# A change to a kernel

A Trainium2 kernel in Tile for eight cores. Each change is traced through the code before it is run; then its result is given, and at the end why.

## The inputs

From the reference program:

~~~python
D_MODEL = 1024
BATCH = 1
SEQ = 1024
DEPTH = 2
MEM_LEN = 256
BRANCH_WIDTH = D_MODEL // 2
N_BRANCH = 3
DA_QK_DIM = 64
DA_V_DIM = 2 * DA_QK_DIM
DA_WIDTH = BRANCH_WIDTH
DA_HEADS = DA_WIDTH // DA_V_DIM
DA_QK_WIDTH = 2 * DA_HEADS * DA_QK_DIM
RW_HEAD = 64
RW_WIDTH = BRANCH_WIDTH
RW_HEADS = RW_WIDTH // RW_HEAD
RW_DECAY_LORA = 64
RW_AAA_LORA = 64
RW_SHIFT_WIDTH = 3 * RW_WIDTH + RW_DECAY_LORA + RW_AAA_LORA
MU_SPLITS = (RW_WIDTH, 2 * RW_WIDTH, 3 * RW_WIDTH, 3 * RW_WIDTH + RW_DECAY_LORA)
CA_HEADS = 4
CA_WIDTH = BRANCH_WIDTH
CA_HEAD_DIM = CA_WIDTH // CA_HEADS
ROPE_THETA = 500000.0
ROPE_FRAC = 4
Q_BLOCK = 128
NORM_EPS = 1e-6
GN_EPS = 64e-5
IN_SIZES = (
    DA_QK_WIDTH, DA_QK_WIDTH, DA_WIDTH, DA_WIDTH,
    RW_WIDTH, RW_WIDTH, RW_WIDTH, RW_DECAY_LORA, RW_AAA_LORA,
    RW_WIDTH,
    CA_WIDTH, CA_WIDTH,
    N_BRANCH * D_MODEL,
)
IN_WIDTH = sum(IN_SIZES)
IN_SPLITS = tuple(sum(IN_SIZES[:i + 1]) for i in range(len(IN_SIZES) - 1))
def setup_float32(seed: int = 0) -> dict:
    key = jax.random.key(0)
    ks = jax.random.split(key, 24)
    L = DEPTH
    n = lambda k, shape, s: s * jax.random.normal(k, shape, jnp.float32)
    return {
        'x': n(ks[0], (BATCH, SEQ, D_MODEL), 1.0),
        'mem': n(ks[1], (BATCH, MEM_LEN, D_MODEL), 1.0),
        'norm_g': 1.0 + n(ks[2], (L, D_MODEL), 0.05),
        'mem_norm_g': 1.0 + n(ks[3], (L, D_MODEL), 0.05),
        'w_in': n(ks[4], (L, D_MODEL, IN_WIDTH), D_MODEL ** -0.5),
        'w_mem_kv': n(ks[5], (L, D_MODEL, 2 * CA_WIDTH), D_MODEL ** -0.5),
        'da_q_norm': 1.0 + n(ks[6], (L, DA_QK_DIM), 0.05),
        'da_k_norm': 1.0 + n(ks[7], (L, DA_QK_DIM), 0.05),
        'da_lambda': n(ks[8], (L, 4, DA_QK_DIM), 0.1),
        'da_subln': 1.0 + n(ks[9], (L, DA_V_DIM), 0.05),
        'rw_mu': jax.random.uniform(ks[10], (L, RW_SHIFT_WIDTH), jnp.float32),
        'rw_w0': -3.0 + n(ks[11], (L, RW_WIDTH), 1.0),
        'rw_w_up': n(ks[12], (L, RW_DECAY_LORA, RW_WIDTH), 0.1),
        'rw_a0': n(ks[13], (L, RW_WIDTH), 0.1),
        'rw_a_up': n(ks[14], (L, RW_AAA_LORA, RW_WIDTH), RW_AAA_LORA ** -0.5),
        'rw_k_k': 0.85 + n(ks[15], (L, RW_WIDTH), 0.05),
        'rw_k_a': 1.0 + n(ks[16], (L, RW_WIDTH), 0.05),
        'rw_r_k': n(ks[17], (L, RW_HEADS, RW_HEAD), 0.1),
        'rw_ln_g': 1.0 + n(ks[18], (L, RW_WIDTH), 0.05),
        'rw_ln_b': n(ks[19], (L, RW_WIDTH), 0.02),
        'ca_q_norm': 1.0 + n(ks[20], (L, CA_HEAD_DIM), 0.05),
        'ca_k_norm': 1.0 + n(ks[21], (L, CA_HEAD_DIM), 0.05),
        'w_branch': n(ks[22], (L, N_BRANCH, BRANCH_WIDTH, D_MODEL), BRANCH_WIDTH ** -0.5),
        'w_out': n(ks[23], (L, D_MODEL, D_MODEL), D_MODEL ** -0.5),
    }
def setup_float32(seed=0):
    import zlib
    import numpy as np
    out = dict(_drawn_inputs(seed))
    spreads = {}
    factors = {'mem_norm_g': 8.0,
     'da_q_norm': 3.146,
     'da_k_norm': 3.028,
     'da_lambda': 3.619,
     'da_subln': 3.262,
     'rw_a0': 3.156,
     'rw_k_k': 3.698,
     'rw_ln_b': 6.058,
     'ca_q_norm': 8.0,
     'ca_k_norm': 8.0}
    for name, (base, spread) in spreads.items():
        noise = np.random.default_rng([zlib.crc32(name.encode()), seed]).standard_normal(out[name].shape)
        drawn = base * np.exp(spread * noise) if base else spread * noise
        out[name] = __import__('jax').numpy.asarray(drawn.astype(out[name].dtype))
    for name, factor in factors.items():
        out[name] = (out[name] * factor).astype(out[name].dtype)
    return out
def setup_inputs():
    return {k: jnp.asarray(v).astype(jnp.bfloat16) for k, v in setup_float32(0).items()}
~~~

## The kernel

This version passes the check below. Parts that the changes do not touch are left out, as marked.

~~~python
import contextlib
import math
import ml_dtypes
import numpy as np
from concourse import bass, mybir
BF = mybir.dt.bfloat16
F32 = mybir.dt.float32
I32 = mybir.dt.int32
F32R = mybir.dt.float32r
AF = mybir.ActivationFunctionType
OP = mybir.AluOpType
AX = mybir.AxisListType
PSUM = bass.MemoryType.PSUM
DBG = [None]
ALL = ("core_a", "core_b", "hbm")
GROUPS = [list(range(8))]
NT = 8
NCH = 5
C = 64
LDC = -0.5 * math.exp(-0.5)
EPS = 1e-6
GN_EPS = 64e-5
# ... lines 23 to 39 left out
    def put(name, a):
        nonlocal off
        a = np.asarray(a, np.float32)
        assert a.shape[0] == 128
        cols[name] = (off, a.shape[1])
        parts.append(a)
        off += a.shape[1]
# ... lines 47 to 50 left out
    same = (p // C) == (f // C)
# ... lines 52 to 78 left out
class Mixer:
    WINDOW, NEED = 3.4, 1.6
    def __init__(self):
        self.now = 0.0
        self.lanes = []
        self.wide = []
    def add(self, gen, at=0.0, bulk=False):
        ln = [gen, self.now + at, bulk]
        self.lanes.append(ln)
        return ln
    def _recent(self):
        self.wide = [w for w in self.wide if w[0] > self.now - self.WINDOW]
        return sum(w[1] for w in self.wide)
    def pump(self, until, only=None):
        while self.now < until:
            if only is not None and only not in self.lanes:
                return
            ready = [ln for ln in self.lanes if ln[1] <= self.now]
            if not ready:
                nxt = min((ln[1] for ln in self.lanes), default=until)
                self.now = min(until, nxt)
                continue
            bulk = [ln for ln in ready if ln[2]]
            rest = [ln for ln in ready if not ln[2]]
            ln = bulk[0] if bulk and (not rest or self._recent() < self.NEED) else rest[0]
            r = next(ln[0], None)
            if r is None:
                self.lanes.remove(ln)
                continue
            cost, sleep = r
            self.now += cost
            if ln[2]:
                self.wide.append((self.now, cost))
            ln[1] = self.now + sleep
    def main(self, gen):
        for cost, gap in gen:
            self.now += cost
            if cost > 1.7:
                self.wide.append((self.now, cost))
            self.pump(self.now + gap)
    def drain(self, ln):
        self.pump(1e9, only=ln)
def kernel(tc, ins, outs):
    nc = tc.nc
    V, S, G, T = nc.vector, nc.scalar, nc.gpsimd, nc.tensor
    dbg = DBG[0] or (lambda n, a: None)
    out = outs[0]
    cst_np, cols, rope_np = _constants()
    cst_d = nc.inline_tensor(cst_np, name="kcst")
    rope_d = nc.inline_tensor(rope_np, name="krope")
    pid = nc.sync.partition_id()
    pida = nc.scalar.partition_id()
    w_in = ins["w_in"]
    mix = Mixer()
    with contextlib.ExitStack() as es:
        one = es.enter_context(tc.sbuf_pool(name="one", bufs=1))
        par = es.enter_context(tc.sbuf_pool(name="par", bufs=2))
        wk = es.enter_context(tc.sbuf_pool(name="wk", bufs=1))
        wch = es.enter_context(tc.sbuf_pool(name="wchp", bufs=NCH))
        sm = es.enter_context(tc.sbuf_pool(name="sm", bufs=2))
        psp = es.enter_context(tc.tile_pool(name="psp", bufs=3, space=PSUM))
        psr = es.enter_context(tc.tile_pool(name="psr", bufs=2, space=PSUM))
        psd = es.enter_context(tc.tile_pool(name="psd", bufs=3, space=PSUM))
        ET = mybir.EngineType
        es.enter_context(tc.manual_schedule(engines={ET.PE, ET.Activation, ET.DVE, ET.SP}))
        def ps_p(dt=F32):
            return psp.tile([128, 512 if dt == F32 else 1024], dt, name="pp")
        def ps_r(dt=F32):
            return psr.tile([128, 512 if dt == F32 else 1024], dt, name="pr")
        def ps_d(dt=F32):
            return psd.tile([128, 512 if dt == F32 else 1024], dt, name="pd")
        ld = nc.sync.dma_start
        lda = nc.scalar.dma_start
        cst = one.tile([128, cst_np.shape[1]], BF, name="cst")
        rope = one.tile([128, 2, NT, 8], F32, name="rope")
        x0 = one.tile([128, 1024], BF, name="x0")
        ld(out=x0[:], in_=ins["x"][0])
        lda(out=cst[:], in_=cst_d[:, :])
        def cc(name):
            o, n = cols[name]
            return cst[:, o : o + n]
        ident = cc("ident")
        ident32 = one.tile([128, 128], F32, name="ident32")
        def bc8(ap2d, n=NT):
            return ap2d.unsqueeze(1).to_broadcast([ap2d.shape[0], n, ap2d.shape[1]])
        def bcl(ap2d, m):
            return ap2d.unsqueeze(2).to_broadcast([ap2d.shape[0], ap2d.shape[1], m])
        def fl(t):
            return t[:].rearrange("p a b -> p (a b)")
        def rsqrt(v, n, scale, eps, tag):
            h = sm.tile([128, n], F32, name="rs_h" + tag)
            y = sm.tile([128, n], F32, name="rs_y" + tag)
            t = sm.tile([128, n], F32, name="rs_t" + tag)
            if eps < 1e-20:
                V.tensor_scalar(h[:], v, -0.5 * scale, -0.5 * eps, OP.mult, OP.min)
            else:
                V.tensor_scalar(h[:], v, -0.5 * scale, -0.5 * eps, OP.mult, OP.add)
            V.tensor_single_scalar(y[:].bitcast(I32), h[:].bitcast(I32), 0x7FFFFFFF, OP.bitwise_and)
            V.tensor_scalar(y[:].bitcast(I32), y[:].bitcast(I32), -0.5, float(0x5F3759DF - (1 << 22)), OP.mult, OP.add)
            for _ in range(3):
                if n == 1:
                    V.tensor_scalar(t[:], y[:], y[:, 0:1], h[:, 0:1], OP.mult, OP.mult)
                else:
                    V.tensor_tensor(t[:], y[:], y[:], OP.mult)
                    V.tensor_tensor(t[:], t[:], h[:], OP.mult)
                V.scalar_tensor_tensor(y[:], t[:], 1.5, y[:], OP.add, OP.mult)
            return y
        def load_params(l, ld, pid):
            q = {}
            def b(name, ap, n):
                t = par.tile([128, n], BF, name="p_" + name)
                ld(out=t[:], in_=ap.partition_broadcast(128))
                q[name] = t
            mu = par.tile([128, 3], BF, name="p_mu")
            G.memset(mu[64:128, 2:3], 0.0)
            ld(out=mu[:, 0:1], in_=ins["rw_mu"][l, 1536:1664].unsqueeze(1))
            for i in range(3):
                src = ins["rw_mu"][l, bass.ds(pid * 64 + 512 * i, 64)].unsqueeze(1)
                ld(out=mu[64 * (i % 2) : 64 * (i % 2) + 64, 1 + i // 2 : 2 + i // 2], in_=src)
            q["mu"] = mu
            up = par.tile([128, 64], BF, name="p_up")
# ... lines 200 to 202 left out
            b0 = par.tile([128, 64], BF, name="p_b0")
# ... lines 204 to 211 left out
            qk = par.tile([128, 128], BF, name="p_qkg")
            ld(out=qk[:, 0:64], in_=ins["da_q_norm"][l].partition_broadcast(128))
            ld(out=qk[:, 64:128], in_=ins["da_k_norm"][l].partition_broadcast(128))
            q["qkg"] = qk
            b("sub", ins["da_subln"][l], 128)
            lam = par.tile([128, 4, 64], BF, name="p_lam")
# ... lines 218 to 220 left out
        def load_ng(l):
            t = par.tile([128, 1024], BF, name="p_ng")
            ld(out=t[:], in_=ins["norm_g"][l].partition_broadcast(128))
            return t
        def cs(dst, l, c0, n):
            ld(out=dst, in_=w_in[l, :, c0 if isinstance(c0, slice) else bass.ds(c0, n)].rearrange("(k p) c -> p k c", p=128))
        def load_rw_w(l):
            rw = one.tile([128, 8, 320], BF, name="w_rw")
            cs(rw[:, :, 0:128], l, slice(3584, 3712), 128)
            for i in range(3):
                cs(rw[:, :, 128 + i * 64 : 192 + i * 64], l, pid * 64 + (2048 + 512 * i), 64)
            return rw
        def load_da_w(l):
            da = one.tile([128, 8, 256], BF, name="w_da")
            cs(da[:, :, 0:64], l, pid * 64, 64)
            cs(da[:, :, 64:128], l, pid * 64 + 512, 64)
            cs(da[:, :, 128:256], l, (pid // 2) * 128 + 1024, 128)
            return da
        order = []
        for l in range(2):
            for n, o in (("zb", 3712), ("za", 1536), ("q", 4224), ("zc", 4736)):
                order.append(((l, n), w_in[l, :, o : o + 512], BF))
            for j in (4, 5, 0, 1, 2, 3):
                order.append(((l, "g", j), w_in[l, :, 5248 + 512 * j : 5760 + 512 * j], BF))
            for n in (2, 0, 1):
                if l == 0 and n == 2:
                    for i in range(2):
                        order.append(((l, "b", n, i), ins["w_branch"][l, n, 256 * i : 256 * i + 256], F32R))
                else:
                    order.append(((l, "b", n, 0), ins["w_branch"][l, n], BF))
            for i in range(2):
                if l == 0:
                    order.append(((l, "o", i), ins["w_out"][l, 512 + 256 * i : 768 + 256 * i], F32R))
                else:
                    order.append(((l, "o", i), ins["w_out"][l, 512 * i : 512 * i + 512], BF))
        keys = [o[0] for o in order]
        loaded = {}
        gate = [None]
        def prefetch(upto):
            while len(loaded) < min(upto, len(order)):
                key, src, dt = order[len(loaded)]
                t = wch.tile([128, 4096 if dt == BF else 2048], dt, name="wch")
                i = (ld if dt == BF else G.dma_start)(
                    out=t[:].rearrange("p (k c) -> p k c", k=src.shape[0] // 128), in_=src.rearrange("(k p) c -> p k c", p=128)
                )
                if gate[0] is not None:
                    tc.add_manual_dep(
                        i.ins, gate[0], mybir.DependencyInfo(mybir.DependencyClass.Sync, mybir.DependencyReason.DATA), reason="after the gather"
                    )
                    gate[0] = None
                loaded[key] = t
        hold = [0]
        def used(key):
            hold[0] = max(hold[0], keys.index(key) + 1 + NCH)
            prefetch(hold[0])
        def norm_and_send(x_ap, ng, l, parts=None):
            junk = wk.tile([128, 1024], BF, name="junk", tag="dsq")
            ssq = sm.tile([128, 2], F32, name="ssq")
            for j in range(2):
                js = slice(j * 512, j * 512 + 512)
                S.activation(junk[:, js], x_ap[:, js], AF.Square, accum_out=ssq[:, j : j + 1])
            s1 = sm.tile([128, 1], F32, name="ssq1")
            V.tensor_tensor(s1[:], ssq[:, 0:1], ssq[:, 1:2], OP.add)
            rn = rsqrt(s1[:], 1, 1.0 / 1024, EPS, "1")
            h = wk.tile([128, 1024], BF, name="h", tag="loT")
            hl = one.tile([128, 8, 128], BF, name="hl")
            for j in range(2):
                js = slice(j * 512, j * 512 + 512)
                V.scalar_tensor_tensor(h[:, js], x_ap[:, js], rn[:, 0:1], ng[:, js], OP.mult, OP.mult)
                pt = ps_p(BF)
                for k in range(4):
                    T.transpose(pt[:, k * 128 : k * 128 + 128], h[:, j * 512 + k * 128 : j * 512 + k * 128 + 128], ident)
                e = S.activation(hl[:, 4 * j : 4 * j + 4, :].rearrange("p a b -> p (a b)"), pt[:, 0:512], AF.Copy)
            hT = one.tile([128, 8, 1032], BF, name="hT")
            V.memset(hT[:, :, 7:8], 0.0)
            view = hT[:, :, 8:1032].rearrange("p k (r t) -> p k r t", r=8)
            with tc.collective(replica_groups=GROUPS, shared_outs=[view], sems=1) as co:
                (recv,) = co.sems
                co.remote_dma_broadcast_einops(view, hl[:], remote_sem=recv, repeat="R p k t -> S p k R t")
                co.wait_inc(recv, 16, acquire=[view])
            gate[0] = e.ins.name
            def low_part():
                h32 = wk.tile([128, 1024], F32, name="h32", tag="qk")
                hlo = wk.tile([128, 1024], BF, name="hlo", tag="rkT")
                for j in range(2):
                    js = slice(j * 512, j * 512 + 512)
                    V.scalar_tensor_tensor(h32[:, js], x_ap[:, js], rn[:, 0:1], ng[:, js], OP.mult, OP.mult)
                    V.tensor_tensor(hlo[:, js], h32[:, js], h[:, js], OP.subtract)
                yield
                ll = one.tile([128, 8, 128], BF, name="ll")
                pt = ps_p(BF)
                for k in range(8):
                    T.transpose(pt[:, k * 128 : k * 128 + 128], hlo[:, k * 128 : k * 128 + 128], ident)
                e = S.activation(fl(ll), pt[:], AF.Copy)
                lo = None
                if l == 0:
                    gate[0] = e.ins.name
                    lo = one.tile([128, 8, 1024], BF, name="lo", tag="allm")
                    lv = lo[:].rearrange("p k (r t) -> p k r t", r=8)
                    with tc.collective(replica_groups=GROUPS, shared_outs=[lv], sems=1) as co:
                        (recv,) = co.sems
                        co.remote_dma_broadcast_einops(lv, ll[:], remote_sem=recv, repeat="R p k t -> S p k R t")
                        co.wait_inc(recv, 16, acquire=[lv])
                yield ll, lo
            return hT, hl, low_part()
        mem = {}
        def mem_load(after):
            lg = (pid // 4)
            hd = (pid % 4)
            memt = wk.tile([128, 2, 1024], BF, name="memt", tag="xf")
            i = ld(out=memt[:], in_=ins["mem"][0].rearrange("(a p) d -> p a d", p=128))
            tc.add_manual_dep(i.ins, after, mybir.DependencyInfo(mybir.DependencyClass.Sync, mybir.DependencyReason.DATA), reason="after the gather")
            g = wk.tile([128, 1024], BF, name="memg", tag="yT")
            ld(out=g[:], in_=ins["mem_norm_g"][bass.ds(lg, 1)][0].partition_broadcast(128))
            wkv = wk.tile([128, 8, 256], BF, name="wkv", tag="brA")
            for j in range(2):
                ld(
                    out=wkv[:, :, j * 128 : j * 128 + 128],
                    in_=ins["w_mem_kv"][bass.ds(lg, 1), :, bass.ds(hd * 128 + 512 * j, 128)][0].rearrange("(k p) c -> p k c", p=128),
                )
            gq = wk.tile([128, 2, 128], BF, name="memgq")
            ld(out=gq[:, 0, :], in_=ins["ca_q_norm"][bass.ds(lg, 1)][0].partition_broadcast(128))
            ld(out=gq[:, 1, :], in_=ins["ca_k_norm"][bass.ds(lg, 1)][0].partition_broadcast(128))
            mem.update(memt=memt, g=g, wkv=wkv, gq=gq)
        def mem_lane():
            memt, g, wkv, gq = (mem[n] for n in ("memt", "g", "wkv", "gq"))
            ssq = sm.tile([128, 2], F32, name="mssq")
            mT = wk.tile([128, 8, 256], BF, name="mT", tag="brB")
            mL = wk.tile([128, 8, 256], BF, name="mL")
            junk = wk.tile([128, 1024], BF, name="junk", tag="yc")
            for a in range(2):
                S.activation(junk[:], memt[:, a, :], AF.Square, accum_out=ssq[:, a : a + 1])
            rn = rsqrt(ssq[:], 2, 1.0 / 1024, EPS, "2")
            yield 0, 4.0
            for a in range(2):
                h = wk.tile([128, 1024], BF, name="mh", tag="cP")
                hlo = wk.tile([128, 1024], BF, name="mhlo", tag="cPT")
                for j in range(2):
                    js = slice(j * 512, j * 512 + 512)
                    h32 = wk.tile([128, 512], F32, name="mh32", tag="cqT")
                    V.scalar_tensor_tensor(h32[:], memt[:, a, js], rn[:, a : a + 1], g[:, js], OP.mult, OP.mult)
                    S.activation(h[:, js], h32[:], AF.Copy)
                    V.tensor_tensor(hlo[:, js], h32[:], h[:, js], OP.subtract)
                yield 0, 4.0
                for src, dst in ((h, mT), (hlo, mL)):
                    pt = ps_p(BF)
                    for j in range(8):
                        T.transpose(pt[:, j * 128 : j * 128 + 128], src[:, j * 128 : j * 128 + 128], ident)
                    S.activation(dst[:, :, a * 128 : a * 128 + 128], pt[:].rearrange("p (a b) -> p a b", a=8), AF.Copy)
                    yield 0.55, 0.5
            yield 0, 1.0
            pk = ps_p()
            for a in range(2):
                for m, src in enumerate((mT, mL)):
                    for k in range(8):
                        T.matmul(pk[:, a * 256 : a * 256 + 256], src[:, k, a * 128 : a * 128 + 128], wkv[:, k, :], start=k == 0 and m == 0, stop=k == 7 and m == 1)
                    yield 0.9, 0
            kv = wk.tile([128, 2, 256], F32, name="kv", tag="cqT")
            S.activation(kv[:].rearrange("p a b -> p (a b)"), pk[:], AF.Copy)
            ks = sm.tile([128, 2], F32, name="mks")
            for a in range(2):
                S.activation(junk[:, 0:128], kv[:, a, 0:128], AF.Square, accum_out=ks[:, a : a + 1])
            rk = rsqrt(ks[:], 2, 1.0 / 128, EPS, "2")
            gg = wk.tile([128, 128], F32, name="gg")
            V.tensor_tensor(gg[:], gq[:, 0, :], gq[:, 1, :], OP.mult)
            kn = wk.tile([128, 2, 128], F32, name="kn", tag="cP")
            for a in range(2):
                V.scalar_tensor_tensor(kn[:, a, :], kv[:, a, 0:128], rk[:, a : a + 1], gg[:], OP.mult, OP.mult)
            snd = wk.tile([128, 512], F32R, name="memsnd", tag="yT")
            yield 0, 6.0
            pt = ps_p()
            for a in range(2):
                T.transpose(pt[:, a * 128 : a * 128 + 128], kn[:, a, :], ident32[:])
            V.tensor_copy(snd[:, 0:256], pt[:, 0:256])
            V.tensor_copy(snd[:, 256:512].rearrange("p (a b) -> p a b", a=2), kv[:, :, 128:256])
            while "dalo" not in flags:
                yield 0.01, 1.0
            allm = one.tile([128, 8, 512], F32R, name="allm")
            with tc.collective(replica_groups=GROUPS, shared_outs=[allm[:]], sems=1) as co:
                (recv,) = co.sems
                co.remote_dma_broadcast_einops(allm[:], snd[:], remote_sem=recv, repeat="R p f -> S p R f")
                co.wait_inc(recv, 16, acquire=[allm[:]])
            yield 0.3, 12.0
            flags["allm"] = allm
        flags = {}
        def rw_main(l, q, w, hT, res):
            f = fl
            mu32 = sm.tile([128, 3], F32, name="mu32")
            V.tensor_copy(mu32[:], q["mu"][:])
            om = sm.tile([128, 3], F32, name="om32")
            V.tensor_scalar(om[:], mu32[:], -1.0, 1.0, OP.mult, OP.add)
            tiles = {}
            def proj(g, M, hf):
                pw = ps_r()
                for k in range(8):
                    T.matmul(pw[0:M, :], w[:, k, g * 128 : g * 128 + M], hT[:, k, 8 + 512 * hf : 520 + 512 * hf], start=k == 0, stop=k == 7)
                if hf == 0:
                    pS = wk.tile([128, 1026], F32, name="pS%d" % g, tag="pS" + "aba"[g])
                    V.memset(pS[:, 0:1], 0.0)
                    dst = wk.tile([128, 1024], BF, name=("loT", "rkT", "vT")[g])
# ... lines 421 to 425 left out
            for hf in range(2):
                loT = proj(0, 128, hf)
                S.activation(loT[0:64, hf * 512 : hf * 512 + 512], loT[0:64, hf * 512 : hf * 512 + 512], AF.Tanh)
                yield 1.75, 0
            for hf in range(2):
                rkT = proj(1, 128, hf)
                yield 1.75, 0
            th = []
            for j in range(2):
                pw = ps_r()
                T.matmul(pw[:], cc("ones")[j * 64 : j * 64 + 1, :], bc8(q["b0"][j * 64 : j * 64 + 1, :]), start=True, stop=False, skip_group_check=True)
                for i in range(NT):
                    T.matmul(
                        pw[:, i * 64 : i * 64 + 64],
                        loT[j * 64 : j * 64 + 64, i * 128 : i * 128 + 128],
                        q["up"][j * 64 : j * 64 + 64, :],
                        start=False,
# ... lines 443 to 445 left out
                t = wk.tile([128, NT, 64], F32 if j == 0 else BF, name="th%d" % j)
                S.activation(f(t), pw[:], AF.Tanh, scale=0.5)
                th.append(t)
                if j == 0:
                    sg = wk.tile([128, NT, 64], BF, name="sg")
# ... lines 451 to 455 left out
            E = {}
# ... lines 457 to 460 left out
            rk = wk.tile([128, NT, 128], BF, name="rk")
            pt = ps_r(BF)
            for i in range(NT):
                T.transpose(pt[:, i * 128 : i * 128 + 128], rkT[:, i * 128 : i * 128 + 128], ident)
            V.tensor_copy(rk[:].rearrange("p a b -> p (a b)"), pt[:])
            r, k = rk[:, :, 0:64], rk[:, :, 64:128]
            for n, pp, sc in (("E1", pci, LDC), ("Ei", pci, -LDC), ("E0", pce, LDC)):
                E[n] = wk.tile([128, NT, 64], BF, name=n)
                S.activation(f(E[n]), pp[:], AF.Exp, scale=sc)
            yield 0.55, 0
            kk = wk.tile([128, NT, 64], BF, name="kk")
            kka = wk.tile([128, NT, 64], BF, name="kka", tag="RkT")
            k1 = wk.tile([128, NT, 64], BF, name="k1", tag="bon")
            G.tensor_tensor(kka[:], k, bc8(q["ka"][:]), OP.mult)
            G.tensor_tensor(k1[:], k, kka[:], OP.subtract)
            tmp = wk.tile([128, NT, 64], BF, name="tmp")
            V.tensor_tensor(kk[:], k, bc8(q["kk"][:]), OP.mult)
            V.tensor_tensor(tmp[:], kk[:], kk[:], OP.mult)
            s8 = sm.tile([128, NT], F32, name="s8")
# ... lines 480 to 482 left out
            cat = wk.tile([128, 4, NT, 64], BF, name="cat", tag="pSa")
            at, rt, bt, kt = (cat[:, j] for j in range(4))
            am = wk.tile([128, NT, 64], BF, name="am")
# ... lines 486 to 493 left out
            fch = wk.tile([128, NT], F32, name="fch")
            S.activation(fch[:], pf[:, 0:NT], AF.Exp, scale=LDC)
            yield 0.8, 0
            v = wk.tile([128, NT, 64], BF, name="v")
# ... lines 498 to 503 left out
            ab = wk.tile([128, NT, 64], BF, name="ab", tag="k2")
            V.tensor_tensor(ab[:], am[:], kk[:], OP.mult)
            V.tensor_tensor(bt, ab[:], E["Ei"][:], OP.mult)
            xT = wk.tile([128, 4, 4, 128], BF, name="xT", tag="pSb")
# ... lines 508 to 525 left out
            k2 = wk.tile([128, NT, 64], BF, name="k2", tag="k2b")
# ... lines 527 to 531 left out
            def chT(j, i, h):
                p = (i % 2) * 64
                return xT[p : p + 64, i // 2, j, h * 64 : h * 64 + 64]
            def chT2(i, h):
                p = (i % 2) * 64
                return xT[p : p + 64, i // 2, 0:2, h * 64 : h * 64 + 64]
            def amat(jl, jr, mname, name, tag=None):
                t = wk.tile([128, NT, 64], BF, name=name, tag=tag or name)
# ... lines 540 to 551 left out
            def amat2(jl, names):
                ts = [wk.tile([128, NT, 64], BF, name=n, tag=g) for n, g in names]
# ... lines 554 to 567 left out
            def v3(p):
                return p[:].rearrange("p (a b) -> p a b", a=NT)
            def masked(p, mname, name, tag=None):
                t = wk.tile([128, NT, 64], BF, name=name, tag=tag or name)
                V.tensor_tensor(t[:], v3(p), bc8(cc(mname)), OP.mult)
                return t
            LT = amat(2, 0, "m_su", "LT")
            D = amat(0, 2, "lv1", "D0")
            yield 1.1, 0
            DT = wk.tile([128, NT, 64], BF, name="DT0")
# ... lines 578 to 582 left out
            def per_chunk(fn):
                for i in range(NT):
                    for h in range(2):
                        fn(i, slice(h * 64, h * 64 + 64), slice(i * 64, i * 64 + 64))
            Z = wk.tile([128, NT, 128], BF, name="Z", tag="loT")
# ... lines 588 to 590 left out
            for s in (2, 4, 8, 16, 32):
                px = ps_r()
                per_chunk(lambda i, hs, fs: T.matmul(px[hs, fs], LT[hs, i, :], D[hs, i, :], start=True, stop=True))
                X = masked(px, "lv%d" % s, "X", "E1")
                yield 0.55, 0
# ... lines 596 to 598 left out
                elif s == 4:
                    pg = ps_r()
                    per_chunk(lambda i, hs, fs: T.matmul(pg[hs, fs], AkT[hs, i, :], v[hs, i, :], start=True, stop=True))
                    S.activation(Z[:, :, 64:128], v3(pg), AF.Copy)
                    yield 0.55, 0.3
# ... lines 604 to 608 left out
                if s != 32:
                    pd = ps_r()
                    per_chunk(lambda i, hs, fs: T.matmul(pd[hs, fs], DT[hs, i, :], X[hs, i, :], start=True, stop=True))
                    D2 = wk.tile([128, NT, 64], BF, name="D%d" % s, tag=("kk", "am")[s.bit_length() % 2])
                    V.tensor_tensor(D2[:], v3(pd), D[:], OP.add)
                    D = D2
                pdt = ps_r()
                per_chunk(lambda i, hs, fs: T.matmul(pdt[hs, fs], X[hs, i, :], DT[hs, i, :], start=True, stop=True))
                DT2 = wk.tile([128, NT, 64], BF, name="DT%d" % s, tag=("tmp", "th1")[s.bit_length() % 2])
                V.tensor_tensor(DT2[:], v3(pdt), DT[:], OP.add)
                DT = DT2
                yield (1.1, 0.3) if s != 32 else (0.55, 0.9)
            WU = wk.tile([128, NT, 128], BF, name="WU", tag="rkT")
# ... lines 622 to 630 left out
            pp_ = ps_r()
            per_chunk(lambda i, hs, fs: T.matmul(pp_[hs, fs], WU[hs, i, 0:64], bt[hs, i, :], start=True, stop=True))
            PT = wk.tile([128, NT, 64], BF, name="PT", tag="Ei")
            V.tensor_tensor(PT[:], v3(pp_), bc8(cc("id64")), OP.add)
# ... lines 635 to 646 left out
            M = wk.tile([128, NT, 64], BF, name="M")
# ... lines 648 to 650 left out
            RW = wk.tile([128, NT, 64], BF, name="RW", tag="E0")
            yl = wk.tile([128, NT, 64], F32, name="yl", tag="th0")
            def side():
                prw = ps_r()
                def rwm(i, hs, fs):
                    T.matmul(prw[hs, fs], WU[hs, i, 0:64], RbT[hs, i, :], start=True, stop=False)
                    T.matmul(prw[hs, fs], rt[hs, i, :], cc("id64")[hs], start=False, stop=True)
                def ylm(i, hs, fs):
                    T.matmul(pl[hs, fs], RbT[hs, i, :], WU[hs, i, 64:128], start=True, stop=False)
                    T.matmul(pl[hs, fs], RkT[hs, i, :], v[hs, i, :], start=False, stop=True)
                def some(fn, i0):
                    for i in range(i0, i0 + 2):
                        for h in range(2):
                            fn(i, slice(h * 64, h * 64 + 64), slice(i * 64, i * 64 + 64))
# ... lines 665 to 674 left out
            tmp2 = wk.tile([128, NT, 64], BF, name="tmp2", tag="AkT")
            bon = wk.tile([128, NT, 64], BF, name="bon")
            G.tensor_tensor(tmp2[:], r, k2[:], OP.mult)
            G.tensor_tensor(tmp2[:], tmp2[:], bc8(q["rk"][:]), OP.mult)
            y = wk.tile([128, NT, 64], F32, name="y", tag="vT")
            ysq = wk.tile([128, NT, 64], BF, name="ysq", tag="D0")
            yb = wk.tile([128, NT, 64], BF, name="yb", tag="DT0")
            snd = wk.tile([128, NT, 64], BF, name="rwsnd", tag="LT")
            def gnorm(h0):
# ... lines 684 to 692 left out
                mean = sm.tile([128, 4], F32, name="mean")
# ... lines 694 to 700 left out
                var = sm.tile([128, 4], F32, name="var")
# ... lines 702 to 710 left out
            for c in range(1, 2 * NT - 1):
# ... lines 712 to 718 left out
                if c == 5:
                    bs = sm.tile([128, NT], F32, name="bs")
# ... lines 721 to 735 left out
            rec = one.tile([128, NT, 64], BF, name="rwrec")
# ... lines 737 to 742 left out
        def da_lane(l, q, wd, hT, lo, res):
            hp = l == 0
            QD = F32 if hp else BF
            qk = wk.tile([128, NT, 2, 64], QD, name="qk")
            vv = wk.tile([128, NT, 128], BF, name="vv")
            for i2 in range(4):
                pw = ps_d()
                for d in range(2):
                    i = 2 * i2 + d
                    for k in range(8):
                        if k == 4:
                            yield 0.55, 0
                        T.matmul(pw[:, d * 256 : d * 256 + 256], hT[:, k, 8 + 128 * i : 136 + 128 * i], wd[:, k, :], start=k == 0, stop=k == 7 and not hp, skip_group_check=hp)
                    if hp:
                        for k in range(8):
                            T.matmul(pw[:, d * 256 : d * 256 + 128], lo[:, k, 128 * i : 128 * i + 128], wd[:, k, 0:128], start=False, stop=k == 7, skip_group_check=True)
                    yield 1.1 if hp else 0.55, 0
                p3 = pw[:].rearrange("p (a b) -> p a b", a=2)
                S.activation(qk[:, 2 * i2 : 2 * i2 + 2].rearrange("p a b c -> p a (b c)"), p3[:, :, 0:128], AF.Copy)
                S.activation(vv[:, 2 * i2 : 2 * i2 + 2, :], p3[:, :, 128:256], AF.Copy)
            res["proj_done"] = True
            flags["dalo"] = True
            if l == 0:
                res["w_da"] = load_da_w(1)
            sq = wk.tile([128, 2 * NT, 64], BF, name="dsq")
            S.activation(sq[:].rearrange("p a b -> p (a b)"), qk[:].rearrange("p a b c -> p (a b c)"), AF.Square)
            ss = sm.tile([128, 2 * NT], F32, name="dss")
            V.tensor_reduce(ss[:], sq[:], AX.X, OP.add)
# ... lines 771 to 773 left out
            rq = sm.tile([128, NT], F32, name="drq")
            V.tensor_scalar(rq[:], rn2[:, :, 0], 0.125, None, OP.mult)
            yield 0, 1.0
            V.tensor_tensor(qk[:].rearrange("p a b c -> p a (b c)"), qk[:].rearrange("p a b c -> p a (b c)"), bc8(q["qkg"][:]), OP.mult)
            V.tensor_tensor(qk[:, :, 1], qk[:, :, 1], bcl(rn2[:, :, 1], 64), OP.mult)
            yield 0, 1.0
            rt = [wk.tile([128, NT, 8], F32, name="rope%d" % j) for j in range(4)]
            for j in range(2):
                t1, t2 = qk[:, :, j, 0:8], qk[:, :, j, 8:16]
                c_, s_ = rope[:, 0], rope[:, 1]
                V.tensor_tensor(rt[0][:], t1, c_, OP.mult)
# ... lines 785 to 791 left out
            qkT = wk.tile([64, 2, 1024], F32R if hp else BF, name="qkT")
            per = 4
            for i0 in range(0, NT, per):
                pt = ps_d(QD)
                for i in range(per):
                    T.transpose(pt[:, i * 128 : i * 128 + 128], qk[:, i0 + i].rearrange("p a b -> p (a b)"), ident32[:] if hp else ident)
                V.tensor_copy(qkT[:, 0, i0 * 128 : (i0 + per) * 128], pt[0:64, 0 : per * 128])
                S.activation(qkT[:, 1, i0 * 128 : (i0 + per) * 128], pt[64:128, 0 : per * 128], AF.Copy)
                yield 0.55 if hp else 0.3, 0
            yield 0, 1.2
            snd = wk.tile([128, NT, 128], BF, name="dasnd", tag="dsq")
            st = {}
            def score(i):
                n = (i + 1) * 128
                pss = []
                mx = sm.tile([128, 2], F32, name="dmx")
# ... lines 808 to 820 left out
                nb = sm.tile([128, 1], F32, name="dnb")
                V.scalar_tensor_tensor(nb[:], mx[:, 0:1], -1.0, rq[:, i : i + 1], OP.mult, OP.mult)
                P = wk.tile([128, 1024], BF, name="dP", bufs=2)
                sums = sm.tile([128, 2], F32, name="dsum")
                for b, (ps_, w) in enumerate(pss):
                    S.activation(P[:, b * 512 : b * 512 + w], ps_[:, 0:w], AF.Exp, bias=nb[:], scale=rq[:, i : i + 1], accum_out=sums[:, b : b + 1])
                rs = sm.tile([128, 1], F32, name="drs", bufs=4)
# ... lines 828 to 832 left out
            def trans(i):
                n = (i + 1) * 128
                P = st[i][0]
# ... lines 836 to 838 left out
                PT = wk.tile([128, 1024], BF, name="dPT", bufs=2)
# ... lines 840 to 845 left out
            def pv(i):
                P, rs, PT = st.pop(i)
                po = ps_p()
                for j in range(i + 1):
                    T.matmul(po[:, 0:128], PT[:, j * 128 : j * 128 + 128], vv[:, j, :], start=j == 0, stop=j == i)
                S.activation(snd[:, i, :], po[:, 0:128], AF.Copy, scale=rs[:])
                return 0.07 * (i + 1)
            tp, tt = {}, {}
            for step in range(NT + 2):
                if step < NT:
                    c = score(step)
                    tp[step] = mix.now + c + 1.6 + 0.3 * (step + 1)
                    yield c, 0
                if 0 <= step - 2 < NT:
                    yield 0, max(0.0, tt[step - 2] - mix.now)
                    yield pv(step - 2), 0
                if 0 <= step - 1 < NT:
                    yield 0, max(0.0, tp[step - 1] - mix.now)
                    c = trans(step - 1)
                    tt[step - 1] = mix.now + c + 0.5 + 0.12 * step
                    yield c, 0
            if l == 0:
                dbg("dasnd", snd[:])
            rec = one.tile([128, NT, 128], BF, name="darec")
            with tc.collective(replica_groups=GROUPS, shared_outs=[rec[:]], sems=1) as co:
                (recv,) = co.sems
                co.remote_dma_broadcast_einops(rec[:], snd[:], remote_sem=recv, rearrange="R p S f -> S p R f")
                co.wait_inc(recv, 16, acquire=[rec[:]])
            res["da"] = rec
            yield 0.3, 6.0
            res["da_here"] = True
        def chunk_w(key):
            prefetch(keys.index(key) + 1)
            return loaded[key]
        def local_lane(l, q, hl, low, res):
            z = {}
            qc = None
            ll = None
            for n in ("zb", "za", "q", "zc"):
                w = chunk_w((l, n))
                if n == "q":
                    if l == 1:
                        ll = next(low)[0]
                    else:
                        ll = low
                hs = (hl, ll) if n == "q" or (n == "zc" and l == 0) else (hl,)
                pw = ps_p()
                for m, h in enumerate(hs):
                    for k in range(8):
                        T.matmul(pw[:], h[:, k, :], w[:, k * 512 : k * 512 + 512], start=k == 0 and m == 0, stop=k == 7 and m == len(hs) - 1)
                        if k % 2 and not (k == 7 and m == len(hs) - 1):
                            yield 0.53, 0
                used((l, n))
                if n == "q":
                    qc = wk.tile([128, 512], F32, name="qc")
                    S.activation(qc[:], pw[:], AF.Copy)
                else:
                    zd = F32 if n == "zc" and l == 0 else BF
                    t = wk.tile([128, 512], zd, name="tz")
                    S.activation(t[:], pw[:], AF.Tanh, scale=0.5)
                    z[n] = wk.tile([128, 512], zd, name="s" + n)
                    V.scalar_tensor_tensor(z[n][:], t[:], 1.0, pw[:], OP.add, OP.mult)
                if l == 1 and n == "zb":
                    next(low)
                yield 0.53, 0
            res["szb"] = z["zb"]
            res["qc"], res["z"] = qc, z
            tg = wk.tile([128, 3072], BF, name="tg")
            for j in (4, 5, 0, 1, 2, 3):
                w = chunk_w((l, "g", j))
                pw = ps_p()
                for k in range(8):
                    T.matmul(pw[:], hl[:, k, :], w[:, k * 512 : k * 512 + 512], start=k == 0, stop=k == 7)
                    if k % 2 and k < 7:
                        yield 0.53, 0
                used((l, "g", j))
                S.activation(tg[:, j * 512 : j * 512 + 512], pw[:], AF.Tanh, scale=0.5)
                yield 0.53, 0
            res["tg"] = tg
        def attend_lane(l, q, res):
            while "allm" not in flags or "qc" not in res:
# ... lines 927 to 930 left out
            sq = wk.tile([128, 4, 128], BF, name="csq", tag="tz")
            S.activation(sq[:].rearrange("p a b -> p (a b)"), qc[:], AF.Square)
            ss = sm.tile([128, 4], F32, name="css")
# ... lines 934 to 939 left out
            qT = wk.tile([128, 512], F32R, name="cqT")
            V.tensor_copy(qT[:], pt[:, 0:512])
            yield 0.55, 3.5
            y = wk.tile([128, 512], F32 if l == 0 else BF, name="yc")
            for h2 in range(2):
# ... lines 945 to 948 left out
                mx = sm.tile([128, 2], F32, name="cmx")
                V.tensor_reduce(mx[:], ps_[:].rearrange("p (a b) -> p a b", a=2), AX.X, OP.max)
                nb = sm.tile([128, 2], F32, name="cnb")
                V.scalar_tensor_tensor(nb[:], mx[:], -1.0, rq[:, 2 * h2 : 2 * h2 + 2], OP.mult, OP.mult)
                P = wk.tile([128, 512], F32, name="cP")
                sums = sm.tile([128, 2], F32, name="csum")
# ... lines 955 to 957 left out
                rs = sm.tile([128, 2], F32, name="crs")
# ... lines 959 to 964 left out
                PT = wk.tile([128, 512], F32R, name="cPT")
# ... lines 966 to 982 left out
            yield 0, 0.8
            while "tg" not in res:
                yield 0.01, 0.5
            tg = res["tg"]
            acc = yield from branch(l, 2, y, tg, None)
            sza = z["za"]
            nl, fac = lam_phase(l, q)
            V.scalar_tensor_tensor(sza[:].rearrange("p (a b) -> p a b", a=4), sza[:].rearrange("p (a b) -> p a b", a=4), fac, bc8(q["sub"][:], 4), OP.mult, OP.mult)
            while "da_here" not in res:
                yield 0.01, 0.5
            d4 = res["da"][:].rearrange("p (h c) f -> p h c f", c=2)
            o = wk.tile([128, 4, 128], F32, name="o", tag="qc")
            V.scalar_tensor_tensor(o[:], d4[:, :, 1, :], nl[:], d4[:, :, 0, :], OP.mult, OP.add)
            sq = wk.tile([128, 4, 128], BF, name="osq", tag="tz")
            S.activation(sq[:].rearrange("p a b -> p (a b)"), o[:].rearrange("p a b -> p (a b)"), AF.Square)
            ss = sm.tile([128, 4], F32, name="oss")
            V.tensor_reduce(ss[:], sq[:], AX.X, OP.add)
            rn = rsqrt(ss[:], 4, 1.0 / 128, EPS, "4")
            ya = wk.tile([128, 512], BF, name="ya", tag="cP")
            for h in range(4):
                V.scalar_tensor_tensor(ya[:, h * 128 : h * 128 + 128], o[:, h, :], rn[:, h : h + 1], sza[:, h * 128 : h * 128 + 128], OP.mult, OP.mult)
            if l == 0:
                dbg("ya", ya[:]); dbg("yc", y[:]); dbg("tg", tg[:])
            yield 0, 6.0
            res["acc"] = yield from branch(l, 0, ya, tg, acc)
        def branch(l, n, y, tg, acc, ps=None):
            ps = ps or ps_p
            hp = l == 0 and n == 2
            yT = wk.tile([128, 512], F32R if hp else BF, name="yT")
# ... lines 1012 to 1016 left out
            AD = F32 if l == 0 else BF
            ws = [chunk_w((l, "b", n, i)) for i in range(2 if hp else 1)]
            wr = lambda k: ws[k // 2][:, (k % 2) * 1024 : (k % 2) * 1024 + 1024] if hp else ws[0][:, k * 1024 : k * 1024 + 1024]
            tmp = wk.tile([128, 1024], AD, name="brt", tag="brB") if acc is not None else None
            if acc is None:
                acc = wk.tile([128, 1024], AD, name="acc", tag="brA")
# ... lines 1023 to 1025 left out
            for j in range(2):
                js = slice(j * 512, j * 512 + 512)
                pw = ps()
                for k in range(4):
                    T.matmul(pw[:], yT[:, k * 128 : k * 128 + 128], wr(k)[:, js], start=k == 0, stop=k == 3)
                    if k == 1:
                        yield 0.53, 0
                g = tg[:, n * 1024 + j * 512 : n * 1024 + j * 512 + 512]
                if first:
                    V.scalar_tensor_tensor(acc[:, js], g, 1.0, pw[:], OP.add, OP.mult)
# ... lines 1036 to 1042 left out
        def lam_phase(l, q):
            lam_init = 0.8 - 0.6 * math.exp(-0.3 * l)
            t = sm.tile([128, 2, 64], F32, name="lt")
            l4 = q["lam"][:].rearrange("p (a b) c -> p a b c", a=2)
            V.tensor_tensor(t[:], l4[:, :, 0, :], l4[:, :, 1, :], OP.mult)
            s2 = sm.tile([128, 2], F32, name="ls")
            V.tensor_reduce(s2[:], t[:], AX.X, OP.add)
            e = sm.tile([128, 2], F32, name="le")
            S.activation(e[:], s2[:], AF.Exp)
            nl = sm.tile([128, 1], F32, name="lnl")
# ... lines 1053 to 1055 left out
        def tail(l, x_ap, res, wo_extra):
            tg, acc = res["tg"], res["acc"]
            yb = wk.tile([128, 512], BF, name="ybl", tag="cPT")
            V.scalar_tensor_tensor(yb[:], res["rw"][:].rearrange("p a b -> p (a b)"), 0.5, res["szb"][:], OP.mult, OP.mult)
            if l == 0:
                dbg("ybl", yb[:])
            for _ in branch(l, 1, yb, tg, acc):
                pass
            hp = l == 0
            mT = wk.tile([128, 1024], F32R if hp else BF, name="mgT", tag="pSa")
            for j2 in range(2):
                pt = ps_r(F32 if hp else BF)
                for j in range(4):
                    T.transpose(pt[:, j * 128 : j * 128 + 128], acc[:, j2 * 512 + j * 128 : j2 * 512 + j * 128 + 128], ident32[:] if hp else ident)
                (V.tensor_copy if j2 == 0 else S.copy)(mT[:, j2 * 512 : j2 * 512 + 512], pt[:, 0:512])
            if hp:
                ws = [chunk_w((l, "o", i)) for i in range(2)]
                wr = lambda k: wo_extra[:, k * 1024 : k * 1024 + 1024] if k < 4 else ws[(k - 4) // 2][:, (k % 2) * 1024 : (k % 2) * 1024 + 1024]
            else:
                ws = [chunk_w((l, "o", i)) for i in range(2)]
                wr = lambda k: ws[k // 4][:, (k % 4) * 1024 : (k % 4) * 1024 + 1024]
            last = l == 1
            xn = one.tile([128, 1024], BF, name="xlast", tag="x0") if last else wk.tile([128, 1024], F32, name="xf")
            if last:
                hT = one.tile([128, 8, 1032], BF, name="hT")
            for j in range(2):
                js = slice(j * 512, j * 512 + 512)
                pw = ps_r()
                for k in range(8):
                    T.matmul(pw[:], mT[:, k * 128 : k * 128 + 128], wr(k)[:, js], start=k == 0, stop=k == 7)
                V.scalar_tensor_tensor(xn[:, js], pw[:], 0.5, x_ap[:, js], OP.mult, OP.add)
                if last:
                    ev = hT[:, :, 8 + 512 * j : 520 + 512 * j]
                    with tc.collective(replica_groups=GROUPS, shared_outs=[ev], sems=1) as co:
                        (recv,) = co.sems
                        co.remote_dma_broadcast_einops(ev, xn[:, js], remote_sem=recv, repeat="R p f -> S p R f")
                        co.wait_inc(recv, 16, acquire=[ev])
                    ld(out=out[0, :, js].rearrange("(r p) f -> p r f", p=128), in_=ev)
            return xn
        ng = load_ng(0)
        w_rw = load_rw_w(0)
        V.tensor_copy(ident32[:], ident)
        w_da = load_da_w(0)
        hT, hl, low = norm_and_send(x0[:], ng, 0)
        next(low)
        ll, lo = next(low)
        q = [load_params(0, ld, pid), None]
        ld(out=rope[:].rearrange("p a b c -> p (a b c)"), in_=rope_d[:, :])
        mem_load(gate[0])
        gate[0] = None
        prefetch(NCH)
        x_ap = x0
        w_da1 = w_rw1 = ng1 = None
        for l in range(2):
            res = {}
            if l == 0:
                mix.now = 0.0
                da = mix.add(da_lane(l, q[l], w_da, hT, lo, res), 8.0)
                mix.add(mem_lane(), 20.0)
                lc = mix.add(attend_lane(l, q[l], res))
                mix.add(local_lane(l, q[l], hl, ll, res), 24.0, bulk=True)
            else:
                da = mix.add(da_lane(l, q[l], w_da, hT, lo, res), 9.0)
                lc = mix.add(attend_lane(l, q[l], res))
                mix.add(local_lane(l, q[l], hl, low, res), bulk=True)
                mix.pump(mix.now + 8.0)
            mix.main(rw_main(l, q[l], w_rw, hT, res))
            mix.drain(da)
            if l == 0:
                w_da = res["w_da"]
                w_rw = load_rw_w(1)
                q[1] = load_params(1, ld, pid)
                ng = load_ng(1)
                wo_extra = one.tile([128, 4096], F32R, name="wo_extra", tag="hT")
                G.dma_start(out=wo_extra[:].rearrange("p (k c) -> p k c", k=4), in_=ins["w_out"][0, 0:512].rearrange("(k p) c -> p k c", p=128))
            else:
                wo_extra = None
            mix.drain(lc)
            x_ap = tail(l, x_ap, res, wo_extra)
            if l == 0:
                dbg("x1", x_ap[:])
                hT, hl, low = norm_and_send(x_ap[:], ng, 1)
                for i in range(2):
                    used((0, "o", i))
~~~

## The check

Each version is built for the chip and then run in the instruction-level simulator with its race detector on. The run must end, and the outputs must be finite and agree with the reference within bounds. A version can fail by a data race, a semaphore race, a deadlock, NaN or inf, wrong values, a read of memory that it has not written, or a refusal by the build. The simulator fills memory that was never written with NaN and refuses most reads of bytes that still belong to an earlier tile. Tile gives a tile its slot at its first write; tiles of one tag take their slots in the order in which the code first writes them, while other ready work may be reordered; a deadlock over slots is found when the kernel is built. The race detector takes semaphore waits and drains, with what follows from them, as order. Queue order serves between TensorE's matmuls and transposes, except in the row-tile case below; on another engine it does not order a compute instruction's write after an earlier compute instruction's read, whatever the distance. It also counts as data races, when nothing orders them, two engines on one PSUM bank and 32-partition quadrant, reads included; two matmuls from different row tiles of one tiling mode into one bank and quadrant; and two Pool instructions in which different Q7 cores both read or both write the same 16 partitions, the cores being counted from each operand's start partition. A wait on an engine's compute instruction covers its earlier compute instructions. Most reads of SBUF or PSUM bytes last written under another tensor's name are refused, padding included.

## Change 1, to the kernel above

~~~diff
--- before.py
+++ after.py
@@ -140,7 +140,7 @@
         psr = es.enter_context(tc.tile_pool(name="psr", bufs=2, space=PSUM))
         psd = es.enter_context(tc.tile_pool(name="psd", bufs=3, space=PSUM))
         ET = mybir.EngineType
-        es.enter_context(tc.manual_schedule(engines={ET.PE, ET.Activation, ET.DVE, ET.SP}))
+        es.enter_context(tc.manual_schedule(engines={ET.SP}))
         def ps_p(dt=F32):
             return psp.tile([128, 512 if dt == F32 else 1024], dt, name="pp")
         def ps_r(dt=F32):
@@ -1108,19 +1108,13 @@
         w_da1 = w_rw1 = ng1 = None
         for l in range(2):
             res = {}
+            run = lambda g: [0 for _ in g]
+            run(rw_main(l, q[l], w_rw, hT, res))
+            run(da_lane(l, q[l], w_da, hT, lo, res))
             if l == 0:
-                mix.now = 0.0
-                da = mix.add(da_lane(l, q[l], w_da, hT, lo, res), 8.0)
-                mix.add(mem_lane(), 20.0)
-                lc = mix.add(attend_lane(l, q[l], res))
-                mix.add(local_lane(l, q[l], hl, ll, res), 24.0, bulk=True)
-            else:
-                da = mix.add(da_lane(l, q[l], w_da, hT, lo, res), 9.0)
-                lc = mix.add(attend_lane(l, q[l], res))
-                mix.add(local_lane(l, q[l], hl, low, res), bulk=True)
-                mix.pump(mix.now + 8.0)
-            mix.main(rw_main(l, q[l], w_rw, hT, res))
-            mix.drain(da)
+                run(mem_lane())
+            run(local_lane(l, q[l], hl, low if l else ll, res))
+            run(attend_lane(l, q[l], res))
             if l == 0:
                 w_da = res["w_da"]
                 w_rw = load_rw_w(1)
@@ -1130,7 +1124,6 @@
                 G.dma_start(out=wo_extra[:].rearrange("p (k c) -> p k c", k=4), in_=ins["w_out"][0, 0:512].rearrange("(k p) c -> p k c", p=128))
             else:
                 wo_extra = None
-            mix.drain(lc)
             x_ap = tail(l, x_ap, res, wo_extra)
             if l == 0:
                 dbg("x1", x_ap[:])
~~~

### Trace

1. The diff, hunk by hunk.
 - Hunk 1: `manual_schedule(engines={ET.SP})` drops PE, Activation and DVE. Ready work on those three engines may now be reordered; SP keeps code order. No buffer or tag changes.
 - Hunk 2: the Mixer interleave is replaced by `run`, which exhausts each generator. Code order per layer becomes all of `rw_main`, all of `da_lane`, `mem_lane` (l=0), all of `local_lane`, all of `attend_lane`. Among the tags touched through the new order: in `wk` (bufs=1) loT, rkT, qk, dsq, cP, cPT, cqT, yT, yc, brA, brB, tz, qc; in `one` allm; PSUM tags pp, pr, pd. `mix.pump(mix.now + 8.0)` at l=1 goes.
 - Hunk 3: `mix.drain(lc)` goes.

2. Does any polling loop spin for ever? `mem_lane` polls `while "dalo" not in flags`; `da_lane` ran first and set it. `attend_lane` polls for "allm", "qc", "tg" and "da_here". These are set by `mem_lane` (`flags["allm"] = allm`), `local_lane` (`res["qc"], res["z"] = qc, z`, `res["tg"] = tg`) and `da_lane` (`res["da_here"] = True`), all run earlier. At l=1 "allm" is still in `flags`. All loops exit at once.

3. Do names survive? `lo` at l=1 is the tile from layer 0, but `hp = l == 0` keeps it unread. `low if l else ll` gives `local_lane` the tile at l=0 and the generator at l=1, matching `ll = next(low)[0]` and `ll = low`. `mix.now` is still 0.0 from `__init__`, and `da_lane` uses it only in yielded numbers, which `run` throws away. `res["w_da"]` is set in `da_lane` at l=0. Nothing is undefined.

4. Does losing manual order on PE, Activation and DVE open a race? Tile records the dependencies of the traced instructions and generates the waits, so data hazards stay covered under another schedule. For matmul groups sharing a bank, such as `pw[:, d * 256 : d * 256 + 256]` with start flags, two groups write disjoint columns of one tile. In `da_lane` with hp, the d=0 group is complete in code order before the d=1 group's `start=k == 0` clears the bank's bits, as the Trainium skill describes for `first_mm`. Whether the scheduler could swap these matmuls, the printed code does not settle; it is kept as a possible fault only.

5. Layer 0, tags by hand.
 - allm: `lo` is written before the loop, read by `da_lane`, then `allm` is first written in `mem_lane`, later in code. Release precedes reuse.
 - loT: `h` (norm_and_send, l=0) is read by the transposes and by `low_part`. Both `next(low)` calls come before the loop, so every reader of `h` precedes the write of the `loT` tile.
 - rkT: `hlo`, then the `rkT` tile, then `WU`; `hlo`'s readers also come before the loop.
 - qk: `h32`, then `qk`; same.
 - yT: memg, memsnd, then the branch yT, in that code order. brA: wkv, acc. cP: mh, mh, kn, cP, cP, ya. Each last reader precedes the next first write in code.
 - wch: `chunk_w` and `used` follow the list `order`, and `local_lane` consumes it in that order, then branches 2, 0, 1, then "o". No chunk is asked for ahead of a predecessor's reader.
 Layer 0 shows no slot cycle in the printed lines.

6. Layer 1: where is `low_part` advanced? `hT, hl, low = norm_and_send(x_ap[:], ng, 1)` leaves the generator untouched. Its first step is `V.tensor_tensor(hlo[:, js], h32[:, js], h[:, js], OP.subtract)`, which reads `h` (tag loT) and writes `hlo` (tag rkT). The only advance at l=1 is in `local_lane`: `if l == 1 and n == "zb": next(low)`, then `ll = next(low)[0]` at "q".
 Before the change, `local_lane` was added with start 0, `da_lane` with 9.0, and `mix.pump(mix.now + 8.0)` ran before `rw_main`. "zb" is four yields of 0.53, about 2.1 units, then `next(low)`; "za" ends near 4.2 and the second `next(low)` follows. So both advances were traced ahead of `rw_main`. Now all of `rw_main` and `da_lane` are traced first.

7. Tag order that results at l=1, one slot each.
 - loT: h, then the `loT` tile (`name=("loT", "rkT", "vT")[g]`, g=0), then Z (`tag="loT"`).
 - rkT: the `rkT` tile (g=1), then WU (`tag="rkT"`), then `hlo`.
 - qk: `qk` of `da_lane`, then `h32`.
 Question: can the scheduler reorder out of it, since DVE is free? Tiles of one tag are first written in the code's order, so `hlo` cannot be written before WU has its slot and gives it up.

8. Following the wait both ways.
 - The `loT` tile's first write needs `h` released. `h`'s release depends on all accessors, the subtract into `hlo` included.
 - The subtract needs `hlo`'s slot in rkT, hence WU released, hence every reader of WU done. One printed reader is `T.matmul(pp_[hs, fs], WU[hs, i, 0:64], bt[hs, i, :], ...)`.
 - `pp_ = ps_r()` comes from tag pr with two slots. Ahead of it in that tag is the tanh pair's `pw = ps_r()`, whose matmuls read `loT[j * 64 : j * 64 + 64, i * 128 : i * 128 + 128]`. With 2 buffers, both taken by the pair's two tiles, and other pr tiles between (px, pd, pdt for five trips), `pp_` cannot get a slot until such a `pw` is released, which needs its matmuls, which need the `loT` tile written.
 - So loT tile → h released → hlo subtract → WU released → pp_ matmul → pr slot → pw's matmuls → loT tile. The cycle closes.
 The body of `proj` is partly left out, but its tile line with the name `loT` and the later in-place `S.activation(loT[0:64, ...], ..., AF.Tanh)` are printed, so the tile is written in `rw_main`. The default tag is the name. The middle of the WU computation is left out and not needed.

9. Could a second slot or different storage break the cycle? `wk` is made with `bufs=1`, and none of h, hlo, loT, rkT, Z or WU passes its own bufs. `h` has `tag="loT"` and `hlo` has `tag="rkT"`. No escape. The qk tag adds another link: `h32` waits for `da_lane`'s `qk` readers, which finish independently of `rw_main`'s loT.

10. Weighing. The possible reordering in step 4 would appear in a run as wrong values. The cycle in steps 6 to 8 holds on every schedule, because it rests on tag order and true reads, and is met when the build allocates slots. No printed line makes the build refuse for space or an illegal operand earlier. The forecast is a slot deadlock in layer 1, found at build.

Verdict before the run: it deadlocks (chance of passing: 3 in 100).

### Result

The version deadlocked.

~~~text
concourse.bass_interp.DeadlockException: Deadlock detected!
Tile pS2_2268 (needed by I-2269, InstMemset from kernel.py::419) is waiting for a slot of tag 'pSa' of pool 'wk' (bufs=1); all of that tag's slots are held by pS0_2190.
Tile loT_2192 (needed by I-2194, InstTensorScalarPtr from kernel.py::424) is waiting for a slot of tag 'loT' (without tag= or offset=, a tile's tag is its name) of pool 'wk' (bufs=1); all of that tag's slots are held by h_2151.
Tile pr_2208 (needed by I-2209, InstMatmult from kernel.py::416) is waiting for a slot of tag 'pr' (without tag= or offset=, a tile's tag is its name) of pool 'psr' (bufs=2); all of that tag's slots are held by pr_2181, pr_2196.
Tile wch_3488 (needed by I-3489, InstDMACopy from kernel.py::263) is waiting for a slot of tag 'wch' (without tag= or offset=, a tile's tag is its name) of pool 'wchp' (bufs=5); all of that tag's slots are held by wch_2097, wch_2173, wch_2175, wch_3433, wch_3454.
If the tiles on a line above must be live at the same time, raise bufs= for their tag or give some of them another tag.
Core 0, ins I-2195, InstActivation from kernel.py::428 deadlocked waiting for instruction I-2194, InstTensorScalarPtr from kernel.py::424 to complete in instruction I-2195
Core 0, ins I-2207, InstActivation from kernel.py::428 deadlocked waiting for instruction I-2206, InstTensorScalarPtr from kernel.py::424 to complete in instruction I-2207
Core 0, ins I-2210, InstMatmult from kernel.py::416 deadlocked waiting for instruction I-2209, InstMatmult from kernel.py::416 to start in instruction I-2210
Core 0, ins I-2211, InstMatmult from kernel.py::416 deadlocked waiting for instruction I-2210, InstMatmult from kernel.py::416 to start in instruction I-2211
Core 0, ins I-2220, InstActivation from kernel.py::423 deadlocked waiting for instruction I-2216, In
~~~

## Trying a fix

Steps 6 to 8 found this fault. In the message `loT_2192` waits on `h_2151` and `pr_2208` on `pr_2181` and `pr_2196`. `wch_3488` waits because `local_lane` is stopped at "q": there `next(low)` traces `low_part`'s `pt = ps_p(BF)` ahead of "q"'s `pw` and every later tile of tag pp, and its transposes read `hlo`. The repair must trace both steps of `low_part` before layer 1's `rw_main`.

~~~diff
--- before.py
+++ after.py
@@ -885,8 +885,5 @@
                 w = chunk_w((l, n))
                 if n == "q":
-                    if l == 1:
-                        ll = next(low)[0]
-                    else:
-                        ll = low
+                    ll = low
                 hs = (hl, ll) if n == "q" or (n == "zc" and l == 0) else (hl,)
                 pw = ps_p()
@@ -906,6 +903,4 @@
                     z[n] = wk.tile([128, 512], zd, name="s" + n)
                     V.scalar_tensor_tensor(z[n][:], t[:], 1.0, pw[:], OP.add, OP.mult)
-                if l == 1 and n == "zb":
-                    next(low)
                 yield 0.53, 0
             res["szb"] = z["zb"]
@@ -1114,5 +1109,5 @@
             if l == 0:
                 run(mem_lane())
-            run(local_lane(l, q[l], hl, low if l else ll, res))
+            run(local_lane(l, q[l], hl, ll, res))
             run(attend_lane(l, q[l], res))
             if l == 0:
@@ -1131,2 +1126,4 @@
                 for i in range(2):
                     used((0, "o", i))
+                next(low)
+                ll, lo = next(low)
~~~

Now `h32`, `hlo` and `ll` are traced before layer 1's `rw_main`, so `h` and `hlo` give up loT and rkT first, as in layer 0. `lo` becomes None in layer 1, where `hp` keeps it unread. No tile or byte is added. What remains is a fault that the deadlock hid: reordered matmul groups in one PSUM bank, or a slot cycle through left-out lines of layer 1. Chance of passing: 77 in 100.

The patched version passed the check.

The pass confirms that tracing both steps of `low_part` before layer 1's `rw_main` removes the deadlock; it was not run on a chip. The patch cures the fault and keeps the new lane order. It gives up advancing `low_part` between layer 1's projections. "The repair must trace both steps" is too strong: other tags for `h`, `hlo` and `h32` could serve. The reading of the `wch` line is inferred; the message names no weight key.

## Why change 1 failed

The deciding rule is the stated one: tiles of one tag are first written in code order, and here `loT` and `rkT` have one slot each, `pr` two. A reader traced late keeps its tile's slot, whatever order the engines are given. That alone is only a wait; it locks here because the late reader of `h` writes `hlo`, whose slot comes after `WU`, and `WU`'s reader into `pp_` needs a `pr` slot behind tiles that wait for the `loT` tile. In the kernel above, `mix.pump(mix.now + 8.0)` advanced `low` twice before `rw_main`, so every reader of `h` and `hlo` stood in the code ahead of the tiles of `rw_main` that take their slots.

On a chip. The build stops while the instructions are being ordered, so no program exists and nothing reaches a chip.

The trace in hindsight. Steps 6 to 8 decided it. Step 6 is false in "four yields of 0.53, about 2.1 units, then `next(low)`": for "zb" the yields before `next(low)` come at k = 1, 3 and 5, three of them, 1.59 units; the fourth follows it. It also calls the subtract the first step of `low_part`, where the write of `h32` that the subtract reads comes before it.

Step 8's chain is longer than the jam reported: the held `pr` tiles are the first two, likely those of `proj(0, 128, hf)`, well before the tanh pair or `pp_`. Its "(px, pd, pdt for five trips)" is one too many for pd, which `if s != 32` limits to four.

Step 9's claim that `da_lane`'s `qk` readers "finish independently" rested partly on left-out lines. Step 4's doubt about swapped groups stayed open before the deadlock; the patched version keeps those lines and the freed schedule and passed the simulator, which settles nothing about the chip.

To carry over. When a change moves where a generator is advanced, list the first writes in each tag in the new code order, with its number of slots, and check that no access which must end before a tile is released waits, directly or through other slots, for a tile that needs that release.
